# A change to a kernel

A Trainium2 kernel in Tile. Each change is traced through the code before it is run; then its result is given, and at the end why.

## The inputs

From the reference program:

~~~python
D_MODEL = 1024
BATCH = 1
SEQ = 256
DEPTH = 1
SSM_EXPAND = 2
D_INNER = SSM_EXPAND * D_MODEL
SSM_HEAD_DIM = 64
SSM_HEADS = D_INNER // SSM_HEAD_DIM
SSM_GROUPS = 4
D_STATE = 128
CONV_WIDTH = 4
SSD_CHUNK = 128
CONV_DIM = D_INNER + 2 * SSM_GROUPS * D_STATE
ATTN_HEADS = 16
KV_HEADS = 4
HEAD_DIM = 64
WINDOW = 128
N_EXPERTS = 32
TOP_K = 4
D_FF = D_MODEL
SWIGLU_LIMIT = 7.0
SWIGLU_ALPHA = 1.702
MOE_BLOCK = 256
N_BRANCHES = 2
LN_EPS = 1e-5
RMS_EPS = 1e-5
DEEPNORM_ALPHA = (2 * DEPTH) ** 0.25
DEEPNORM_BETA = (8 * DEPTH) ** -0.25
IN_SPLITS = (D_INNER, CONV_DIM, SSM_HEADS, ATTN_HEADS * HEAD_DIM, KV_HEADS * HEAD_DIM, KV_HEADS * HEAD_DIM, N_BRANCHES * D_MODEL)
IN_DIM = sum(IN_SPLITS)
V_SPLIT_INDEX = 5
kernel_name = 'hybrid_ssd_swa_moe_deepnorm'
~~~

The reference program's inputs, by name, type and shape:

~~~text
x: float32 [1, 256, 1024]
w_in: float32 [1, 1024, 8736]
conv_w: float32 [1, 4, 3072]
conv_b: float32 [1, 3072]
dt_bias: float32 [1, 32]
a_log: float32 [1, 32]
d_skip: float32 [1, 32]
ssm_norm_w: float32 [1, 2048]
w_ssm_out: float32 [1, 2048, 1024]
attn_sinks: float32 [1, 16]
w_attn_out: float32 [1, 1024, 1024]
b_gates: float32 [1, 2048]
w_mix_out: float32 [1, 1024, 1024]
ln1_g: float32 [1, 1024]
ln1_b: float32 [1, 1024]
w_router: float32 [1, 1024, 32]
b_router: float32 [1, 32]
w_gate_up: float32 [1, 32, 1024, 2048]
b_gate_up: float32 [1, 32, 2048]
w_down: float32 [1, 32, 1024, 1024]
b_down: float32 [1, 32, 1024]
ln2_g: float32 [1, 1024]
ln2_b: float32 [1, 1024]
~~~

## The kernel

This version passes the check below.

~~~python
import math
from contextlib import ExitStack
import concourse.bass as bass
import concourse.tile as tile
from concourse import mybir
from concourse._compat import with_exitstack
F = mybir.dt.float32
R = mybir.dt.float32r
I32 = mybir.dt.int32
AF = mybir.ActivationFunctionType
OP = mybir.AluOpType
AX = mybir.AxisListType
P = 128
D = 1024
NT = 256
KD = D // P
DI = 2048
NH = 32
NG = 4
NE = 32
CAP = 64
ALPHA = 2.0 ** 0.25
OFF_Z, OFF_XBC, OFF_DT, OFF_Q, OFF_K, OFF_V, OFF_G = 0, 2048, 5120, 5152, 6176, 6432, 6688
NEG = -1.0e30
NPAIR = 10
AH = 9
EXP_LN = "natural_log_exp_and_others"
EXP_TANH = "exp_and_others"
SILU = "silu_and_others"
OVER, AL = 27, 7
BIAS = 12 * 18 + 4
DT, DD, DE = 2, 4, 2
D3 = 4
L1 = 2
LG, LS = 1, 1
R1, R2 = 2.0, 2.0
SIDE = {"bank": 4, "xe": 1, "w4": 4}
TB = {"w1": 4, "w2": 3, "w4": 4}
@with_exitstack
def hybrid_layer(ctx, tc, x, w_in, conv_w, conv_b, dt_bias, a_log, d_skip, norm_w, w_ssm_out,
                 sinks, w_attn_out, b_gates, w_mix, ln1_g, ln1_b, w_router, b_router,
                 w_gate_up, b_gate_up, w_down, b_down, ln2_g, ln2_b, out, cap=CAP):
    nc = tc.nc
    ctx.enter_context(tc.manual_schedule())
    const = ctx.enter_context(tc.tile_pool(name="const", bufs=1))
    gran = ctx.enter_context(tc.tile_pool(name="gran", bufs=NPAIR))
    dram = ctx.enter_context(tc.tile_pool(name="dram", bufs=1, space=bass.MemoryType.DRAM))
    lone = ctx.enter_context(tc.tile_pool(name="lone", bufs=1))
    psum = ctx.enter_context(tc.tile_pool(name="psum", bufs=8, space=bass.MemoryType.PSUM))
    def ptile(name, dt=F):
        return gran.tile([P, 4096], dt, name=name, tag="g")
    def pair(name, dt=F):
        t = ptile(name, dt)
        return t[:, 0:2048], t[:, 2048:4096]
    def bank(name):
        return psum.tile([P, 512], F, name=name, tag="bank")
    def act(o, i, func=AF.Copy, **kw):
        return nc.scalar.activation(o, i, func, **kw)
    def tt(o, a, b, op):
        return nc.vector.tensor_tensor(o, a, b, op=op)
    def ts(o, a, s1, s2, op0, op1=None):
        if op1 is None:
            return nc.vector.tensor_scalar(o, a, s1, None, op0=op0)
        return nc.vector.tensor_scalar(o, a, s1, s2, op0=op0, op1=op1)
    def stt(o, a, s, b, op0, op1, **kw):
        return nc.vector.scalar_tensor_tensor(o, a, s, b, op0=op0, op1=op1, **kw)
    def mm(o, l, r, start, stop):
        return nc.tensor.matmul(o, l, r, start=start, stop=stop)
    def rows(ap, n, off=0):
        return bass.AP(tensor=ap.tensor, offset=ap.offset + off, ap=[[0, P], [1, n]])
    def sub_lo(lo, src, hi):
        tt(lo, src, hi.bitcast(F), OP.subtract)
    stream = []
    def add(ap, b):
        stream.append((ap, b))
    def w_cols(w, k0, nk, c0, nb):
        return w[0, k0 * P:(k0 + nk) * P, c0:c0 + nb].rearrange("(k p) n -> p k n", p=P)
    st = {"dma": 0, "split": 0, "la": 1}
    raws, splits = {}, {}
    single = lone.tile([P, 2048], F, name="single")
    ring = pair("ring")
    early, used, turn_ = {}, [-1, -1], [0]
    def load_raw(i, t):
        ap, nb = stream[i]
        t3 = t.rearrange("p (k n) -> p k n", n=nb)
        nk = 2048 // nb // len(halves(i))
        for k in range(len(halves(i))):
            nc.sync.dma_start(t3[:, k * nk:k * nk + nk], ap[:, k * nk:k * nk + nk])
        raws[i] = t
    def prefetch_raw():
        while st["dma"] < S_E:
            i = st["dma"]
            if i not in early:
                if used[turn_[0]] >= st["split"]:
                    break
                load_raw(i, ring[turn_[0]])
                used[turn_[0]] = i
                turn_[0] ^= 1
            st["dma"] += 1
    def load_early(*idx):
        for i, t in zip(idx, pair("ring")):
            early[i] = t
            load_raw(i, t)
    moe = [0]
    def prefetch(upto):
        while moe[0] < min(upto, len(stream) - S_E):
            m = moe[0]
            ap, nb = stream[S_E + m]
            t = ptile(f"w{m}").rearrange("p (k n) -> p k n", n=nb)
            last = S_E + m == len(stream) - 1
            for ks in (slice(0, 2), slice(2, 3), slice(3, 4)) if last else (slice(0, 4096 // nb),):
                nc.sync.dma_start(t[:, ks], ap[:, ks])
            raws[S_E + m] = t
            moe[0] += 1
    def halves(i):
        return [slice(0, 1024), slice(1024, 2048)] if i == 0 else [slice(0, 2048)]
    clock, due = [0], {}
    def later(d, fn):
        due.setdefault(clock[0] + d, []).append(fn)
    def run_due():
        for t in sorted(t for t in due if t <= clock[0]):
            for fn in due.pop(t):
                fn()
    def weights(i):
        prefetch_raw()
        split_ahead(i)
        prefetch_raw()
        nb = stream[i][1]
        return tuple(t.rearrange("p (k n) -> p k n", n=nb) for t in splits.pop(i))
    def expert_weights(n):
        m = n // 2
        prefetch(m + 1 + st["ahead"])
        t = raws[S_E + m]
        nk = t.shape[1] // 2
        return t[:, nk * (n % 2):nk * (n % 2) + nk].rearrange("p k (h n) -> p (k h) n", n=1024)
    def split_ahead(i):
        new = []
        while st["split"] <= min(i + st["la"], S_E - 1) and st["split"] in raws:
            j = st["split"]
            raw = raws.pop(j)
            hi, lo = pair(f"w{j}", R)
            for hs in halves(j):
                act(hi[:, hs], raw[:, hs])
                new.append((lo[:, hs], raw[:, hs], hi[:, hs]))
            splits[j] = (hi, lo)
            st["split"] += 1
        run_due()
        for lo, raw, hi in new:
            sub_lo(lo, raw, hi)
    def add_in(off, n):
        for j in range(n):
            add(w_cols(w_in, 0, 8, off + 256 * j, 256), 256)
    ORDER = ([("k", 0), ("v", 0)] + [("c", j) for j in (8, 9, 10, 11)]
             + [x_ for j in range(4) for x_ in (("q", j), ("c", 2 * j), ("c", 2 * j + 1))]
             + [("z", j) for j in range(4)] + [("g", j) for j in range(8)])
    for kind, j in ORDER:
        if kind == "z":
            for kh in range(2):
                add(w_cols(w_in, 4 * kh, 4, OFF_Z + 512 * j, 512), 512)
        else:
            off = {"c": OFF_XBC, "q": OFF_Q, "k": OFF_K, "v": OFF_V, "g": OFF_G}[kind]
            add(w_cols(w_in, 0, 8, off + 256 * j, 256), 256)
    S_AO = len(stream)
    for j in range(4):
        add(w_cols(w_attn_out, 0, 8, 256 * j, 256), 256)
    S_SO = len(stream)
    for j in range(4):
        for kh in range(2):
            add(w_cols(w_ssm_out, 8 * kh, 8, 256 * j, 256), 256)
    S_MIX = len(stream)
    for hf in range(2):
        for kh in range(2):
            add(w_cols(w_mix, 4 * kh, 4, 512 * hf, 512), 512)
    S_E = len(stream)
    slots = []
    for e in range(NE + 1):
        for kp in range(4 if e < NE else 0):
            slots.extend(("u", e, 2 * kp + j) for j in range(2))
            add(w_gate_up[0, e, 256 * kp:256 * (kp + 1)].rearrange("(p j) n -> p j n", j=2), 2048)
        for kp in range(2 if e else 0):
            slots.extend(("d", e - 1, 2 * kp + j) for j in range(2))
            add(w_down[0, e - 1, 512 * kp:512 * (kp + 1)].rearrange("(p j) n -> p j n", j=4), 1024)
    front = ExitStack()
    work = front.enter_context(tc.tile_pool(name="work", bufs=2))
    def w1(shape, name, dt=F):
        return work.tile(shape, dt, name=name, tag="w1", bufs=TB["w1"])
    def w2(shape, name):
        return work.tile(shape, F, name=name, tag="w2", bufs=TB["w2"])
    def w4(shape, name):
        return work.tile(shape, F, name=name, tag="w4", bufs=TB["w4"])
    def sm(name, n=64, dt=F):
        return work.tile([P, n], dt, name=name, bufs=1)
    def s64(name, shape=(P, 64), dt=F):
        return work.tile(list(shape), dt, name=name, tag="s64", bufs=6)
    xn3 = single.rearrange("p (c d) -> p c d", d=D)
    for c in range(2):
        nc.sync.dma_start(xn3[:, c], x[0, c * P:(c + 1) * P])
    for _ in range(2):
        prefetch_raw()
    wdt = w1([P, KD, 32], "wdt")
    nc.sync.dma_start(wdt, w_in[0, :, OFF_DT:OFF_DT + 32].rearrange("(k p) n -> p k n", p=P))
    cnat = w1([P, P], "cnat")
    nc.sync.dma_start(cnat[0:96], conv_w[0].rearrange("t (b p) -> (t b) p", p=P))
    nc.sync.dma_start(cnat[96:120], conv_b[0].rearrange("(b p) -> b p", p=P))
    dtb = work.tile([32, 1], F, name="dtb", bufs=1)
    nc.sync.dma_start(dtb, dt_bias[0].rearrange("(p o) -> p o", o=1))
    alog = sm("alog", 32)
    nc.sync.dma_start(alog, rows(a_log, 32))
    dsk = sm("dsk", 32)
    nc.sync.dma_start(dsk, rows(d_skip, 32))
    snk = sm("snk", 16)
    nc.sync.dma_start(snk, rows(sinks, 16))
    gnat = w2([16, P], "gnat")
    nc.sync.dma_start(gnat, b_gates[0].rearrange("(b p) -> b p", p=P))
    nc.scalar.preload_act_table_set(EXP_TANH)
    jp = w1([P, P], "jp")
    nc.gpsimd.iota(jp, pattern=[[1, P]], base=0, channel_multiplier=-1,
                   allow_small_or_imprecise_dtypes=True)
    ident = const.tile([P, P], F, name="ident")
    ts(ident, jp, 0.0, None, OP.is_equal)
    tle = sm("tle", P)
    ts(tle, jp, 0.0, None, OP.is_ge)
    tgt = sm("tgt", P)
    ts(tgt, jp, 0.0, None, OP.is_lt)
    slt = const.tile([P, P], F, name="slt")
    ts(slt, jp, 0.0, None, OP.is_gt)
    msk = sm("msk", 2 * P)
    ts(msk[:, 0:P], slt, NEG, None, OP.mult)
    ts(msk[:, P:2 * P], slt, 1.0, -NEG, OP.subtract, OP.mult)
    io64 = const.tile([P, 2, 64], F, name="io64")
    nc.gpsimd.iota(io64, pattern=[[0, 2], [1, 64]], base=0, channel_multiplier=0,
                   allow_small_or_imprecise_dtypes=True)
    if cap < 64:
        nc.vector.memset(io64[:, :, cap:], -5.0)
    xh, xl = (t.rearrange("p (k t) -> p k t", t=NT) for t in pair("x", R))
    xb = [bank(f"xt{kk}").rearrange("p (k c t) -> p k c t", k=2, c=2) for kk in range(4)]
    for kk in range(4):
        for k2 in range(2):
            nc.tensor.transpose(xb[kk][:, k2, 0], xn3[:, 0, (2 * kk + k2) * P:(2 * kk + k2 + 1) * P], ident)
    for kk in range(4):
        for k2 in range(2):
            nc.tensor.transpose(xb[kk][:, k2, 1], xn3[:, 1, (2 * kk + k2) * P:(2 * kk + k2 + 1) * P], ident)
        v = xb[kk].rearrange("p k c t -> p k (c t)")
        act(xh[:, 2 * kk:2 * kk + 2], v)
        sub_lo(xl[:, 2 * kk:2 * kk + 2], v, xh[:, 2 * kk:2 * kk + 2])
    tasks = []
    owed, pend = [0.0], [False]
    left = dict(SIDE)
    def need(d, when=None, **n):
        return clock[0] + d, when, n
    def done(**n):
        for k, v in n.items():
            left[k] += v
    def start(d, *gens):
        later(d, lambda: tasks.extend((t, next(t)) for t in gens))
    def advance():
        for i, (t, (at_, when, n)) in enumerate(tasks):
            if at_ > clock[0] or any(left[k] < v for k, v in n.items()) or (when and not when()):
                continue
            del tasks[i]
            for k, v in n.items():
                left[k] -= v
            try:
                tasks.insert(i, (t, next(t)))
            except StopIteration:
                pass
            return True
        return False
    def tick(end):
        clock[0] += 1
        if end:
            pend[0] = True
        else:
            run_due()
            side()
    def side():
        owed[0] = min(owed[0] + st.get("rate", 0), 4)
        while owed[0] >= 1 and advance():
            owed[0] -= 1
    def mm3(o, hi, lo, s, ah, al, first=True, last=True):
        for k in range(8):
            mm(o, hi[:, k, s], ah[:, k], first and k == 0, False)
            mm(o, hi[:, k, s], al[:, k], False, False)
        for k in range(8):
            mm(o, lo[:, k, s], ah[:, k], False, last and k == 7)
    nxt = [0]
    def take():
        nxt[0] += 1
        w = weights(nxt[0] - 1)
        if pend[0]:
            pend[0] = False
            side()
        return w
    def wstat(evac, delay=1):
        hi, lo = take()
        for b in range(2):
            o = bank("ws")[:, 0:NT]
            mm3(o, hi, lo, slice(b * P, (b + 1) * P), xh, xl)
            if delay:
                later(delay, lambda b=b, o=o: evac(b, o))
            else:
                evac(b, o)
            tick(b == 1)
    dtv, av, nega = sm("dtv"), sm("av"), sm("nega", 32)
    dtv3 = dtv.rearrange("p (c h) -> p c h", c=2)
    ccol = sm("ccol", 144)
    gcol = ccol[:, 128:144]
    dtT = w1([32, NT], "dtT")
    wdth, wdtl = w1([P, KD, 32], "wdth", R), w1([P, KD, 32], "wdtl", R)
    def dt_parts():
        act(wdth, wdt)
        sub_lo(wdtl, wdt, wdth)
    def dt_product():
        pdt = bank("pdt")
        for k in range(8):
            mm(pdt[0:32, 0:NT], wdth[:, k], xh[:, k], k == 0, False)
            mm(pdt[0:32, 0:NT], wdth[:, k], xl[:, k], False, False)
            mm(pdt[0:32, 0:NT], wdtl[:, k], xh[:, k], False, k == 7)
        pc = bank("pc")
        nc.tensor.transpose(pc[:, 0:120], cnat[0:120], ident[0:120, 0:120])
        nc.tensor.transpose(pc[:, 128:144], gnat, ident[0:16, 0:16])
        act(ccol[:, 0:120], pc[:, 0:120], scale=0.5)
        act(gcol, pc[:, 128:144], scale=0.5)
        ts(dtT, pdt[0:32, 0:NT], dtb[:, 0:1], None, OP.add)
    def dt_chain():
        pdn = bank("pdn")
        for c in range(2):
            nc.tensor.transpose(pdn[:, 32 * c:32 * c + 32], dtT[:, c * P:(c + 1) * P], ident[0:32, 0:32])
        dtr = s64("dtr")
        act(dtr, pdn[:, 0:64])
        u = s64("sp_u")
        act(u, dtr, AF.Abs)
        act(u, u, AF.Exp, scale=-1.0)
        act(nega, alog, AF.Exp)
        den = s64("sp_d")
        ts(den, u, 2.0, None, OP.add)
        nc.vector.reciprocal(den, den)
        s_ = s64("sp_s")
        tt(s_, u, den, OP.mult)
        s2 = s64("sp_s2")
        tt(s2, s_, s_, OP.mult)
        q_ = s64("sp_q")
        ts(q_, s2, 1.0 / 17.0, None, OP.mult)
        for n in (15, 13, 11, 9, 7, 5, 3):
            stt(q_, q_, 1.0 / n, s2, OP.add, OP.mult)
        stt(q_, q_, 1.0, s_, OP.add, OP.mult)
        ts(dtv, dtr, 0.0, None, OP.max)
        stt(dtv, q_, 2.0, dtv, OP.mult, OP.add)
        stt(av.rearrange("p (c h) -> p c h", c=2), dtv3, -1.0,
            nega[:, None, :].to_broadcast([P, 2, 32]), OP.mult, OP.mult)
    sz = pair("sz")
    BC = sz[1].rearrange("p (s g t) -> p s g t", s=2, g=4)
    qT, cb_t = pair("qcb")
    qT = qT.rearrange("p (b t) -> p b t", t=NT)
    xs = pair("xs")
    xd = pair("xd")
    def conv_block(blk, ps, dst):
        a = w1([P, NT], "cacc")
        w = [ccol[:, 24 * t + blk:24 * t + blk + 1] for t in range(4)]
        act(a, ps, AF.Identity, scale=w[3], bias=ccol[:, 96 + blk:97 + blk])
        def taps():
            for t in (2, 1, 0):
                n = NT - (3 - t)
                stt(a[:, 3 - t:], ps[:, 0:n], w[t], a[:, 3 - t:], OP.mult, OP.add)
        later(1, taps)
        later(2, lambda: act(dst, a, AF.Tanh))
        later(3, lambda: stt(dst, dst, 1.0, a, OP.add, OP.mult))
    def x_natural(j, xc):
        for c in range(2):
            pb = bank(f"xb{j}_{c}")
            for b in range(2):
                nc.tensor.transpose(pb[:, b * P:(b + 1) * P], xc[:, b, c * P:(c + 1) * P], ident)
            pv4 = pb[:, 0:256].rearrange("p (h d) -> p h d", d=64)
            hs = slice(4 * j, 4 * j + 4)
            cs = slice(256 * j, 256 * j + 256)
            tt(xs[c][:, cs].rearrange("p (h d) -> p h d", d=64), pv4,
               dtv3[:, c, hs].unsqueeze(2).to_broadcast([P, 4, 64]), OP.mult)
            tt(xd[c][:, cs].rearrange("p (h d) -> p h d", d=64), pv4,
               dsk[:, hs].unsqueeze(2).to_broadcast([P, 4, 64]), OP.mult)
    def conv(j):
        xc = w2([P, 2, NT], "xc") if j < 8 else None
        def ev(b, ps):
            if j >= 8:
                s, g = divmod(2 * j + b - 16, 4)
                conv_block(2 * j + b, ps, BC[:, s, g])
            else:
                conv_block(2 * j + b, ps, xc[:, b])
                if b:
                    later(5, lambda: x_natural(j, xc))
        wstat(ev, 0)
    cb_t = cb_t.rearrange("p (s g t) -> p s g t", s=4, g=4)
    Bn, cbm, c1 = cb_t[:, 0], [cb_t[:, 1], cb_t[:, 2]], cb_t[:, 3]
    eac, dte = sm("eac", 32), sm("dte", 32)
    ready = set()
    def prep():
        for c in range(2):
            yield need(1, bank=1)
            cs = slice(c * P, (c + 1) * P)
            pb = bank(f"cb{c}").rearrange("p (g t) -> p g t", g=4)
            for g in range(4):
                mm(pb[:, g], BC[:, 0, g, cs], BC[:, 1, g, cs], True, True)
            tt(cbm[c], pb, tle[:, None, :].to_broadcast([P, 4, P]), OP.mult)
            done(bank=1)
        yield need(1, bank=1)
        pb = bank("bnat").rearrange("p (g t) -> p g t", g=4)
        for g in range(4):
            nc.tensor.transpose(pb[:, g], BC[:, 0, g, 0:P], ident)
        act(Bn, pb)
        act(c1, BC[:, 1, :, P:2 * P])
        done(bank=1)
    acn = sm("acn")
    accd = dram.tile([64, P], F, name="accd")
    def decays():
        pa = bank("pacum")
        for c in range(2):
            mm(pa[:, 32 * c:32 * c + 32], tle, av[:, 32 * c:32 * c + 32], True, True)
        mm(pa[:, 64:96], tgt, av[:, 0:32], True, True)
        act(acn, pa[:, 0:64])
        act(eac, pa[:, 32:64], AF.Exp)
        act(dte, pa[:, 64:96], AF.Exp)
    def decay_rows():
        pr = bank("acT")
        nc.tensor.transpose(pr[0:64, 0:P], acn, ident)
        acT = w1([64, P], "acT")
        act(acT, pr[0:64, 0:P])
        nc.scalar.dma_start(accd, acT)
    def ssd(c, g):
        gcs = slice(512 * g, 512 * g + 512)
        yield need(0, w4=1, xe=1 - c)
        E = w4([P, 8, P], "E")
        r = 32 * c + 8 * g
        nc.gpsimd.dma_start(E, accd[r:r + 8].unsqueeze(0).to_broadcast([P, 8, P]))
        if c == 0:
            xe = w2([P, 512], "xe")
            nc.gpsimd.tensor_tensor(xe.rearrange("p (h d) -> p h d", d=64),
                                    xs[0][:, gcs].rearrange("p (h d) -> p h d", d=64),
                                    dte[:, 8 * g:8 * g + 8].unsqueeze(2).to_broadcast([P, 8, 64]), op=OP.mult)
        yield need(DE)
        for h in range(8):
            ts(E[:, h], E[:, h], acn[:, r + h:r + h + 1], 0.0, OP.subtract, OP.min)
        later(1, lambda: act(E, E, AF.Exp))
        later(2, lambda: tt(E, E, cbm[c][:, g, None, :].to_broadcast([P, 8, P]), OP.mult))
        yield need(1, (lambda: g in ready) if c else None, bank=1)
        if c == 0:
            pst = bank(f"st{g}")
            mm(pst, Bn[:, g], xe, True, True)
        else:
            po = bank(f"yo{g}")
            mm(po, c1[:, g], xs[0][:, gcs], True, True)
            def ev():
                tt(po.rearrange("p (h d) -> p h d", d=64), po.rearrange("p (h d) -> p h d", d=64),
                   eac[:, 8 * g:8 * g + 8].unsqueeze(2).to_broadcast([P, 8, 64]), OP.mult)
                tt(xd[1][:, gcs], po, xd[1][:, gcs], OP.add)
                done(bank=1)
            later(1, ev)
        yield need(2, bank=1)
        py = bank(f"yd{c}{g}")
        for h in range(8):
            mm(py[:, 64 * h:64 * h + 64], E[:, h], xs[c][:, 512 * g + 64 * h:512 * g + 64 * h + 64], True, True)
        def add_y():
            tt(xd[c][:, gcs], py, xd[c][:, gcs], OP.add)
            done(bank=1, w4=1)
            print("ALLOC", "ssd", c, g, nxt[0]); ready.add((c, g))
            if c == 0:
                act(xs[0][:, gcs], pst)
                later(1, lambda: ready.add(g))
                done(bank=1, xe=1)
        later(1, add_y)
    kv_t = single
    kT = kv_t[:, 0:1024].rearrange("p (s b t) -> p s b t", s=2, b=2)
    vn = kv_t[:, 1024:1536].rearrange("p (c n) -> p c n", c=2)
    att = {}
    def attention(kv, b):
        ns = 1 + b
        nk = ns * P
        srcs = [1, 0] if b else [0]
        yield need(0, bank=2, w4=1)
        sc = w4([P, 4, 256], "sc")
        pbs = [bank(f"s{kv}{b}{par}").rearrange("p (h n) -> p h n", h=2) for par in range(2)]
        for pr in range(2):
            for i, src in enumerate(srcs):
                for par in range(2):
                    rs = slice(64 * par, 64 * par + 64)
                    mm(pbs[par][:, pr, i * P:(i + 1) * P], qT[rs, 2 * kv + pr, b * P:(b + 1) * P],
                       kT[rs, (kv + par) % 2, kv // 2, src * P:(src + 1) * P], True, True)
        mx, es, sums = [work.tile([P, 4], F, name=n, bufs=4) for n in ("mx", "es", "sums")]
        def masked():
            for par in range(2):
                stt(sc[:, 2 * par:2 * par + 2, 0:nk], pbs[par][:, :, 0:nk], 0.125,
                    msk[:, None, 0:nk].to_broadcast([P, 2, nk]), OP.mult, OP.add)
            sv = snk[:, 4 * kv:4 * kv + 4].rearrange("p (a b) -> p b a", b=2)
            nc.vector.tensor_reduce(mx, sc[:, :, 0:nk], op=OP.max, axis=AX.X)
            mx2 = mx.rearrange("p (b a) -> p b a", b=2)
            tt(mx2, mx2, sv, OP.max)
            tt(es.rearrange("p (b a) -> p b a", b=2), sv, mx2, OP.subtract)
            ts(mx, mx, -1.0, None, OP.mult)
            done(bank=2)
        later(1, masked)
        yield need(2)
        for h in range(4):
            act(sc[:, h, 0:nk], sc[:, h, 0:nk], AF.Exp, bias=mx[:, h:h + 1], accum_out=sums[:, h:h + 1])
        act(es, es, AF.Exp)
        def scaled():
            tt(sums, sums, es, OP.add)
            nc.vector.reciprocal(sums, sums)
            nc.gpsimd.tensor_tensor(sc[:, :, 0:nk], sc[:, :, 0:nk],
                                    sums.unsqueeze(2).to_broadcast([P, 4, nk]), op=OP.mult)
        later(1, scaled)
        yield need(D3, bank=ns)
        pts = []
        for i in range(ns):
            pb = bank(f"pt{kv}{b}{i}").rearrange("p (h t) -> p h t", h=4)
            for h in range(4):
                nc.tensor.transpose(pb[:, h], sc[:, h, i * P:(i + 1) * P], ident)
            def ev(i=i, pb=pb):
                pt = sc.rearrange("p h n -> p (h n)")[:, 512 * i:512 * i + 512].rearrange("p (h t) -> p h t", h=4)
                act(pt, pb)
                pts.append(pt)
                done(bank=1)
            later(1, ev)
        yield need(2, bank=1)
        if "h" not in att:
            att["h"], att["l"] = (t.rearrange("p (b t) -> p b t", t=NT) for t in pair("att", R))
        po = bank(f"ao{kv}{b}")[:, 0:256].rearrange("p (r t) -> p r t", r=2)
        for i, src in enumerate(srcs):
            for par in range(2):
                mm(po[64 * par:64 * par + 64], vn[:, src, 64 * kv:64 * kv + 64], pts[i][:, 2 * par:2 * par + 2],
                   i == 0, i == ns - 1)
        oh = att["h"][:, 2 * kv:2 * kv + 2, b * P:(b + 1) * P]
        ol = att["l"][:, 2 * kv:2 * kv + 2, b * P:(b + 1) * P]
        def parts_():
            print("ALLOC", "attn", kv, b, nxt[0])
            act(oh, po)
            sub_lo(ol, po, oh)
            done(bank=1, w4=1)
        later(1, parts_)
    def rstd(dst, var, n, scale, eps, tag):
        v, y, t = [work.tile([P, n], F, name=x_ + tag, tag=x_, bufs=2) for x_ in ("rs_v", "rs_y", "rs_t")]
        ts(v, var, scale, eps, OP.mult, OP.add)
        act(y, v, AF.Ln)
        act(y, y, AF.Exp, scale=-0.5)
        def newton():
            tt(t, y, y, OP.mult)
            tt(t, t, v, OP.mult)
            ts(t, t, -0.5, 1.5, OP.mult, OP.add)
            tt(dst, y, t, OP.mult)
        return newton
    ss, rst = sm("ss", 8), sm("rst", 8)
    yT = {}
    def gated():
        for g in range(4):
            for c in range(2):
                yield need(0, lambda: (c, g) in ready and ("z", g) in ready)
                v, w, k = xd[c][:, 512 * g:512 * g + 512], sz[c][:, 512 * g:512 * g + 512], 4 * c + g
                stt(v, v, 0.5, w, OP.mult, OP.mult)
                later(1, lambda v=v, w=w, k=k: act(w, v, AF.Square, accum_out=ss[:, k:k + 1]))
        yield need(1)
        nwb = sz[0]
        nc.scalar.dma_start(nwb, rows(norm_w, DI))
        nc.scalar.preload_act_table_set(EXP_LN)
        rstd(rst, ss, 8, 1.0 / 512, 1e-5, "z")()
        nc.scalar.preload_act_table_set(EXP_TANH)
        yield need(1)
        for g in range(4):
            gcs = slice(512 * g, 512 * g + 512)
            if g % 2 == 0:
                print("ALLOC yt", nxt[0]); yT[g // 2] = [t.rearrange("p (b t) -> p b t", t=NT) for t in pair(f"yt{g}", R)]
            for c in range(2):
                stt(xd[c][:, gcs], xd[c][:, gcs], rst[:, 4 * c + g:4 * c + g + 1], nwb[:, gcs], OP.mult, OP.mult)
            for c in range(2):
                yield need(1, bank=1)
                pb = bank(f"yt{g}{c}").rearrange("p (b t) -> p b t", b=4)
                for b in range(4):
                    nc.tensor.transpose(pb[:, b], xd[c][:, 512 * g + b * P:512 * g + (b + 1) * P], ident)
                bs, cs = slice(4 * (g % 2), 4 * (g % 2) + 4), slice(c * P, (c + 1) * P)
                yh, yl = (t[:, bs, cs] for t in yT[g // 2])
                def ev(yh=yh, yl=yl, pb=pb):
                    act(yh, pb)
                    sub_lo(yl, pb, yh)
                    done(bank=1)
                later(1, ev)
        print("ALLOC", "gatedend", nxt[0]); load_early(S_MIX, S_MIX+1)
        prefetch(1)
    def mix_loads():
        xr = single.rearrange("p (c d) -> p c d", d=D)
        nc.sync.dma_start(xr, x[0].rearrange("(c p) d -> p c d", p=P))
        lnc = [w4([P, D], n) for n in ("lng", "lnb")]
        nc.sync.dma_start(lnc[0], rows(ln1_g, D))
        nc.sync.dma_start(lnc[1], rows(ln1_b, D))
        wr3 = w1([P, 8, 32], "wr")
        nc.sync.dma_start(wr3, w_router[0].rearrange("(k p) e -> p k e", p=P))
        br = w1([P, 32], "br")
        nc.sync.dma_start(br, rows(b_router, 32))
        return xr, lnc, wr3, br
    mixin = []
    st["la"], st["rate"] = L1, R1
    gts = []
    def part_dt():
        dt_product()
        later(1, dt_chain)
        later(DD, decays)
        later(DD + 1, decay_rows)
    for kind, j in ORDER:
        if kind == "c":
            conv(j)
            if j == 11:
                start(3, prep())
            elif j < 8 and j % 2:
                start(5, ssd(0, j // 2), ssd(1, j // 2))
        elif kind == "q":
            wstat(lambda b, ps, j=j: act(qT[:, 2 * j + b], ps))
            start(2, attention(j, 0), attention(j, 1))
        elif kind == "k":
            def ev(b, ps):
                act(kT[:, 0, b], ps)
                nc.vector.tensor_copy(kT[0:64, 1, b], ps[64:128])
                nc.vector.tensor_copy(kT[64:128, 1, b], ps[0:64])
            later(1, dt_parts)
            wstat(ev)
            later(DT, part_dt)
        elif kind == "g":
            if j == 0:
                st["la"] = LG
                gts.extend(t.rearrange("p (b t) -> p b t", t=NT) for t in pair("gate"))
            if j == 2:
                mixin.extend(mix_loads())
            def ev(b, ps, j=j):
                act(gts[j // 4][:, 2 * (j % 4) + b], ps, AF.Tanh, scale=0.5,
                    bias=gcol[:, 2 * j + b:2 * j + b + 1])
            wstat(ev)
        elif kind == "v":
            hi, lo = take()
            pv = bank("pv").rearrange("p (c n) -> p c n", c=2)
            for c in range(2):
                cs = slice(c * P, (c + 1) * P)
                for k in range(8):
                    mm(pv[:, c], xh[:, k, cs], hi[:, k], k == 0, False)
                    mm(pv[:, c], xl[:, k, cs], hi[:, k], False, False)
                    mm(pv[:, c], xh[:, k, cs], lo[:, k], False, k == 7)
                if c:
                    later(1, lambda: act(vn, pv))
                tick(c == 1)
        else:
            if j == 0:
                st["rate"] = R2
                start(0, gated())
            pz = [bank(f"z{j}_{c}") for c in range(2)]
            for kh in range(2):
                hi, lo = take()
                for c in range(2):
                    cs = slice(c * P, (c + 1) * P)
                    for k in range(4):
                        kk = 4 * kh + k
                        mm(pz[c], xh[:, kk, cs], hi[:, k], kk == 0, False)
                        mm(pz[c], xh[:, kk, cs], lo[:, k], False, False)
                        mm(pz[c], xl[:, kk, cs], hi[:, k], False, kk == 7)
                    if kh:
                        def ev(c=c, j=j, pz=pz):
                            v = sz[c][:, 512 * j:512 * j + 512]
                            act(v, pz[c], AF.Tanh, scale=0.5)
                            stt(v, v, 1.0, pz[c], OP.add, OP.mult)
                        later(1, ev)
                    tick(c == 1)
            later(2, lambda j=j: ready.add(("z", j)))
    bgn = [w4([32, D], f"bgn{i}") for i in range(2)]
    for i in range(2):
        nc.sync.dma_start(bgn[i], b_gate_up[0, :, D * i:D * i + D])
    mrg = gts[1]
    for n in range(4):
        hi, lo = take()
        for b in range(2):
            ps = bank(f"ya{n}{b}")[:, 0:NT]
            mm3(ps, hi, lo, slice(b * P, (b + 1) * P), att["h"], att["l"])
            later(1, lambda ps=ps, blk=2 * n + b: stt(mrg[:, blk], gts[1][:, blk], 1.0, ps, OP.add, OP.mult))
            tick(b == 1)
    bgu = const.tile([P, 16, 32], F, name="bgu")
    def bias_cols():
        pg = bank("pgu")
        for b in range(16):
            o = 512 * (b // 4 % 2) + b % 4
            nc.tensor.transpose(pg[:, 32 * b:32 * b + 32], bgn[b // 8][:, o:o + 509:4], ident[0:32, 0:32])
        pg3 = pg.rearrange("p (b e) -> p b e", e=32)
        act(bgu[:, 0:8], pg3[:, 0:8])
        ts(bgu[:, 8:16], pg3[:, 8:16], 1.0, None, OP.add)
    mh, ml = (t.rearrange("p (b t) -> p b t", t=NT) for t in pair("m", R))
    def merge(blk, ps):
        t = w1([P, NT], "mg")
        stt(t, gts[0][:, blk], 1.0, ps, OP.add, OP.mult)
        tt(mrg[:, blk], mrg[:, blk], t, OP.add)
        act(mh[:, blk], mrg[:, blk], scale=0.5)
        stt(ml[:, blk], mrg[:, blk], 0.5, mh[:, blk].bitcast(F), OP.mult, OP.subtract)
    st["la"] = LS
    for n in range(4):
        if n == 1:
            prefetch(2)
            nc.scalar.preload_act_table_set(EXP_LN)
        ps = [bank(f"yss{n}{b}")[:, 0:NT] for b in range(2)]
        for kh in range(2):
            hi, lo = take()
            if n == 3 and kh == 1:
                st["la"] = 2
            for b in range(2):
                mm3(ps[b], hi, lo, slice(b * P, (b + 1) * P), *yT[kh], kh == 0, kh == 1)
                if kh:
                    later(1, lambda b=b, n=n, ps=ps: merge(2 * n + b, ps[b]))
                tick(b == 1)
            if n == 0 and kh == 0:
                bias_cols()
    wm = []
    pm = [[bank(f"mix{c}{hf}") for hf in range(2)] for c in range(2)]
    def mix(c, q):
        hf, kh = divmod(q, 2)
        while len(wm) <= q:
            wm.append(take())
        hi, lo = wm[q]
        cs = slice(c * P, (c + 1) * P)
        for k in range(4):
            kk = 4 * kh + k
            mm(pm[c][hf], mh[:, kk, cs], hi[:, k], kk == 0, False)
            mm(pm[c][hf], mh[:, kk, cs], lo[:, k], False, False)
            mm(pm[c][hf], ml[:, kk, cs], hi[:, k], False, kk == 7)
    xr, lnc, wr3, br = mixin
    bst = work.tile([P, 2, 2, 6], F, name="bst", bufs=1)
    def resid(c, hf):
        hs = slice(512 * hf, 512 * hf + 512)
        stt(xr[:, c, hs], xr[:, c, hs], ALPHA, pm[c][hf], OP.mult, OP.add)
        nc.vector.bn_stats(bst[:, c, hf], xr[:, c, hs])
    hn = xr
    hT = [None, None]
    po = [[None, None], [None, None]]
    gw = const.tile([P, 2, 32], F, name="gw")
    posm = const.tile([P, 2, 32], F, name="posm")
    ia = const.tile([P, P], F, name="ia")
    ones = const.tile([P, P], F, name="ones")
    lg, mk = (const.tile([P, 2, 32], F, name=n) for n in ("lg", "mk"))
    nm, sw = (const.tile([P, 2], F, name=n) for n in ("nm", "sw"))
    rp, ex = s64("rp").rearrange("p (c e) -> p c e", c=2), gw
    t8 = s64("t8")[:, 0:16].rearrange("p (c e) -> p c e", c=2)
    ts(ia, ident, ALPHA, None, OP.mult)
    nc.vector.memset(ones, 1.0)
    def norm_scale(bs, tag):
        mv = work.tile([P, 2], F, name="mv" + tag, tag="mv", bufs=2)
        nc.vector.bn_aggr(mv, bs)
        r = work.tile([P, 1], F, name="rr" + tag, tag="rr", bufs=2)
        newton = rstd(r, mv[:, 1:2], 1, 1.0, 1e-5, tag)
        return lambda: newton() or (mv[:, 0:1], r)
    def norm_half(dst, src, mean, r, gb, hs):
        stt(dst, src, mean, gb[0][:, hs], OP.subtract, OP.mult)
        stt(dst, dst, r, gb[1][:, hs], OP.mult, OP.add)
    def norm(dst, src, bs, gb, tag):
        mean, r = norm_scale(bs, tag)()
        for hf in range(2):
            hs = slice(512 * hf, 512 * hf + 512)
            norm_half(dst[:, hs], src[hf], mean, r, gb, hs)
    def turn(c):
        hT[c] = w4([P, 8, P], f"hT{c}")
        for k4 in range(2):
            pb = bank(f"ht{c}{k4}").rearrange("p (k t) -> p k t", k=4)
            for k in range(4):
                nc.tensor.transpose(pb[:, k], hn[:, c, (4 * k4 + k) * P:(4 * k4 + k + 1) * P], ident)
            act(hT[c][:, 4 * k4:4 * k4 + 4], pb)
    pl = [None, None]
    def logits(c):
        pl[c] = bank(f"lg{c}")[:, 0:32]
        for k in range(8):
            mm(pl[c], hT[c][:, k], wr3[:, k], k == 0, k == 7)
    def top(c):
        tt(lg[:, c], pl[c], br, OP.add)
        nc.vector.max(t8[:, c], lg[:, c])
        ts(nm[:, c:c + 1], t8[:, c, 0:1], -1.0, None, OP.mult)
        nc.vector.memset(t8[:, c, 4:8], 3.0e38)
        nc.vector.match_replace(rp[:, c], t8[:, c], lg[:, c], -3.0e38)
        ts(mk[:, c], rp[:, c], -2.9e38, None, OP.is_le)
    pp = bank("pos").rearrange("p (c e) -> p c e", e=32)
    G2 = const.tile([P, 2, 2, 64], F, name="G2")
    def place(c):
        mm(pp[:, c], slt, mk[:, c], c == 0, True)
        stt(posm[:, c], pp[:, c], 1.0, mk[:, c], OP.add, OP.mult)
        ts(posm[:, c], posm[:, c], -1.0, None, OP.add)
    def one_hot(j, c):
        tt(G2[:, c], io64, posm[:, c, 2 * j:2 * j + 2].unsqueeze(2).to_broadcast([P, 2, 64]), OP.is_equal)
    def soft(c):
        act(ex[:, c], lg[:, c], AF.Exp, bias=nm[:, c:c + 1])
        stt(ex[:, c], ex[:, c], 1.0, mk[:, c], OP.mult, OP.mult, accum_out=sw[:, c:c + 1])
        nc.vector.reciprocal(sw[:, c:c + 1], sw[:, c:c + 1])
        ts(gw[:, c], ex[:, c], sw[:, c:c + 1], None, OP.mult)
    def residual(c):
        for hf in range(2):
            po[c][hf] = bank(f"out{c}{hf}")
            hs = slice(512 * hf, 512 * hf + 512)
            mm(po[c][hf], ia, hn[:, c, hs], True, False)
    def first_norm(c):
        norm(hn[:, c], [xr[:, c, 0:512], xr[:, c, 512:1024]], bst[:, c].rearrange("p a b -> p (a b)"), lnc, f"l1{c}")
    run_due()
    st["la"] = 4
    split_ahead(S_MIX)
    prefetch(4)
    mix(0, 0)
    mix(0, 1)
    resid(0, 0)
    prefetch(5)
    mix(1, 0)
    prefetch(6)
    mix(1, 1)
    resid(1, 0)
    prefetch(7)
    mix(0, 2)
    mix(0, 3)
    resid(0, 1)
    mix(1, 2)
    first_norm(0)
    mix(1, 3)
    resid(1, 1)
    prefetch(10)
    turn(0)
    first_norm(1)
    logits(0)
    residual(0)
    top(0)
    turn(1)
    place(0)
    one_hot(0, 0)
    logits(1)
    mm(pp[:, 1], ones, mk[:, 0], True, False)
    residual(1)
    top(1)
    place(1)
    one_hot(0, 1)
    nxt_moe = nxt[0]
    assert nxt_moe == S_E
    cnt = const.tile([1, 1], F, name="cnt")
    cnti = const.tile([1, 1], I32, name="cnti")
    gwT, bd = [], []
    def count_rows():
        mm(pp[:, 2], ones, mk[:, 0], True, False)
        mm(pp[:, 2], ones, mk[:, 1], False, True)
        nc.vector.tensor_reduce(cnt, pp[0:1, 2], op=OP.max, axis=AX.X)
        nc.vector.tensor_copy(cnti, cnt)
    def load_bd():
        bd.append(mo.tile([32, D], F, name="bd", bufs=1))
        nc.gpsimd.dma_start(bd[0], b_down[0])
    def gates_turned(n):
        pgt = bank("gwT")
        for c in range(2):
            nc.tensor.transpose(pgt[0:32, c * P:(c + 1) * P], gw[:, c], ident)
        gwT.append(mo.tile([P, NT], F, name="S", bufs=2))
        at(n + 1, lambda: act(gwT[0][0:32], pgt[0:32, 0:NT]))
    def bias_down():
        for c in range(2):
            for hf in range(2):
                mm(po[c][hf], gwT[0][0:32, c * P:(c + 1) * P], bd[0][:, 512 * hf:512 * hf + 512], False, False)
    front.close()
    mo = ctx.enter_context(tc.tile_pool(name="mo", bufs=2))
    more = ctx.enter_context(tc.tile_pool(name="more", bufs=2))
    st["ahead"] = AH
    XG, acts, hgs = {}, {}, {}
    events = {}
    def at(n, fn, pre=True):
        events.setdefault((n, pre), []).append(fn)
    def fire(n, pre):
        for fn in events.pop((n, pre), []):
            fn()
    def gather(n, j):
        if n is not None:
            one_hot(j, 0)
            one_hot(j, 1)
        XG[j] = more.tile([P, 2, 8, 64], F, name=f"xg{j}", tag="xg")
        def unit(kq, n):
            pb = bank(f"xg{j}{kq}").rearrange("p (q n) -> p q n", q=4)
            for k in range(4):
                o = 256 * (2 * kq + k // 2) + k % 2
                for c in range(2):
                    mm(pb[:, k], hn[:, c, o:o + 255:2], G2[:, c], c == 0, c == 1)
            ev = lambda: act(XG[j][:, :, 4 * kq:4 * kq + 4].rearrange("p e q s -> p q e s"),
                             pb.rearrange("p q (e s) -> p q e s", e=2))
            ev() if n is None else at(n + 1, ev)
        for kq, o in enumerate((1, 4)):
            if n is None:
                unit(kq, None)
            else:
                at(n + o, lambda kq=kq, o=o: unit(kq, n + o), pre=False)
    def done_u(n, e, banks):
        gu, T = [], []
        def evac():
            for hf in range(2):
                t = mo.tile([P, 512], F, name="gu", bufs=2)
                if hf:
                    nc.vector.tensor_copy(t, banks[hf])
                else:
                    act(t, banks[hf])
                gu.append(t)
        def turned():
            g = mo.tile([P, 8, 64], F, name="hg", bufs=1)
            t = mo.tile([P, 8, 64], F, name="hl", bufs=1)
            for hf in range(2):
                pb = bank(f"tu{e}{hf}").rearrange("p (b s) -> p b s", b=4)
                for b in range(4):
                    nc.tensor.transpose(pb[:, b], gu[hf][:, b:b + 509:4], ident)
                bs = slice(4 * hf, 4 * hf + 4)
                tt(g[:, bs], pb[:, :, 0:64], bgu[:, 4 * hf:4 * hf + 4, e:e + 1].to_broadcast([P, 4, 64]), OP.add)
                tt(t[:, bs], pb[:, :, 64:128],
                   bgu[:, 8 + 4 * hf:12 + 4 * hf, e:e + 1].to_broadcast([P, 4, 64]), OP.add)
            ts(g, g, 7.0, None, OP.min)
            ts(t, t, 8.0, -6.0, OP.min, OP.max)
            T.extend((g, t))
        def gated_unit():
            g, t = T
            act(g, g, AF.Silu, scale=1.702)
            a = mo.tile([P, 8, 64], F, name="ac", bufs=2)
            stt(a, g, 1.0 / 1.702, t, OP.mult, OP.mult)
            acts[e] = a
            if e == NE - 1:
                nc.scalar.preload_act_table_set(EXP_LN)
        if e == OVER:
            evac()
            turned()
            gated_unit()
            overflow()
        else:
            at(n + 1, evac)
            at(n + 1, turned, pre=False)
            at(n + 2, gated_unit, pre=False)
    def scale_rows(n, e):
        gg = [mo.tile([P, 2, 64], F, name="gg", bufs=2) for c in range(2)]
        S = mo.tile([P, NT], F, name="S", bufs=2)
        for c in range(2):
            ts(gg[c], io64, posm[:, c, e:e + 1], gw[:, c, e:e + 1], OP.is_equal, OP.mult)
        def f():
            pb = bank(f"S{e}")[:, 0:NT]
            for c in range(2):
                nc.tensor.transpose(pb[:, c * P:(c + 1) * P], gg[c], ident)
            at(n + 2, lambda: act(S, pb))
        at(n + 1, f, pre=False)
        return S
    def done_d(n, e, b_, S):
        y = mo.tile([P, 512], F, name="y", bufs=2)
        last = e == NE - 1
        def f():
            for c in range(2):
                for hf in range(2):
                    rs = slice(64 * hf, 64 * hf + 64)
                    mm(po[c][hf], S[rs, c * P:(c + 1) * P], y[rs], False, last)
        if last:
            act(y, b_)
            f()
        else:
            at(n + 1, lambda: act(y, b_))
            at(n + 1, f, pre=False)
    def overflow():
        ns = (NT - cap) // 2
        def half(t, *shape):
            n = math.prod(shape)
            dims = " ".join("abc"[:len(shape)])
            return t[:, 0:n].rearrange(f"p ({dims}) -> p {dims}", **dict(zip("abc", shape)))
        tx, tg = pair("oxsg")
        tr, te = pair("oraw")
        xg, sg, raw, ev = half(tx, 2, 8, ns), half(tg, 2, 8, ns), half(tr, 2, 1024), half(te, 2, 1024)
        aa = xg
        bk = [bank(f"obk{i}") for i in range(4)]
        ios = half(tx[:, 16 * ns:], 2, ns)
        gs = half(tg[:, 16 * ns:], 2, 2, ns)
        Ss = half(mo.tile([P, 512], F, name="y", bufs=2), 2, NT)
        nc.gpsimd.iota(ios, pattern=[[ns, 2], [1, ns]], base=cap, channel_multiplier=0,
                       allow_small_or_imprecise_dtypes=True)
        def big(w, c0, lhs, e):
            for kp in range(4):
                if w is w_down:
                    rows_ = w[0, e, 512 * (kp // 2):512 * (kp // 2) + 512].rearrange("(p j) n -> p j n", j=4)
                    rows_ = rows_[:, 2 * (kp % 2):2 * (kp % 2) + 2]
                else:
                    rows_ = w[0, e, 256 * kp:256 * (kp + 1), c0:c0 + 1024].rearrange("(k p) n -> p k n", p=P)
                nc.gpsimd.dma_start(raw, rows_)
                for k in range(2):
                    for s in range(2):
                        for hf in range(2):
                            mm(bk[2 * s + hf][0:ns], lhs[:, s, 2 * kp + k], raw[:, k, 512 * hf:512 * hf + 512],
                               kp == 0 and k == 0, kp == 3 and k == 1)
            for s in range(2):
                for hf in range(2):
                    act(ev[0:ns, s, 512 * hf:512 * hf + 512], bk[2 * s + hf][0:ns])
        def flip(o, e, bias):
            for s in range(2):
                for b4 in range(2):
                    pb = bk[2 * s + b4][:, 0:4 * ns].rearrange("p (k n) -> p k n", n=ns)
                    for b in range(4):
                        f = 512 * b4 + b
                        nc.tensor.transpose(pb[:, b], ev[0:ns, s, f:f + 509:4], ident[0:ns, 0:ns])
                    tt(o[:, s, 4 * b4:4 * b4 + 4], pb,
                       bgu[:, bias + 4 * b4:bias + 4 * b4 + 4, e:e + 1].to_broadcast([P, 4, ns]), OP.add)
        def one_expert(e):
            for s in range(2):
                for c in range(2):
                    ts(gs[:, 0, c], ios[:, s], posm[:, c, e:e + 1], None, OP.is_equal)
                    ts(gs[:, 1, c], gs[:, 0, c], gw[:, c, e:e + 1], None, OP.mult)
                for k4 in range(2):
                    pb = bk[k4][:, 0:4 * ns].rearrange("p (k n) -> p k n", n=ns)
                    for k in range(4):
                        kk = slice((4 * k4 + k) * P, (4 * k4 + k + 1) * P)
                        for c in range(2):
                            mm(pb[:, k], hn[:, c, kk], gs[:, 0, c], c == 0, c == 1)
                    act(xg[:, s, 4 * k4:4 * k4 + 4], pb)
                for c in range(2):
                    nc.tensor.transpose(bk[2][0:ns, c * P:(c + 1) * P], gs[:, 1, c], ident)
                act(Ss[0:ns, s], bk[2][0:ns, 0:NT])
            big(w_gate_up, 0, xg, e)
            flip(sg, e, 0)
            ts(sg, sg, 7.0, None, OP.min)
            act(sg, sg, AF.Silu, scale=1.702)
            big(w_gate_up, 1024, xg, e)
            flip(aa, e, 8)
            ts(aa, aa, 8.0, -6.0, OP.min, OP.max)
            ts(sg, sg, 1.0 / 1.702, None, OP.mult)
            tt(aa, aa, sg, OP.mult)
            big(w_down, 0, aa, e)
            for s in range(2):
                for c in range(2):
                    for hf in range(2):
                        mm(po[c][hf], Ss[0:ns, s, c * P:(c + 1) * P], ev[0:ns, s, 512 * hf:512 * hf + 512],
                           False, False)
        cv = nc.values_load(cnti[0:1, 0:1], min_val=0, max_val=NT,
                            engines=[mybir.EngineType.Activation, mybir.EngineType.PE,
                                     mybir.EngineType.DVE, mybir.EngineType.Pool])
        with tc.If(cv > cap):
            for e in range(NE):
                one_expert(e)
    gather(None, 0)
    at(0, lambda: (soft(0), soft(1), nc.scalar.preload_act_table_set(SILU)), pre=False)
    at(4, count_rows, pre=False)
    at(BIAS - 40, load_bd, pre=False)
    at(BIAS, lambda: gates_turned(BIAS), pre=False)
    at(BIAS + 2, bias_down, pre=False)
    cur = None
    for n, (kind, e, kp) in enumerate(slots):
        fire(n, True)
        if kp == 0:
            cur = [bank(f"{kind}{e}{hf}") for hf in range(2 if kind == "u" else 1)]
            if kind == "u" and e % 2 and e + 1 < NE:
                gather(n, e // 2 + 1)
            if kind == "d":
                S = scale_rows(n, e)
            if kind == "u" and e == OVER - 2:
                st["ahead"] = AL
        w = expert_weights(n)
        if kind == "u":
            for hf in range(2):
                for h_ in range(2):
                    mm(cur[hf][64 * h_:64 * h_ + 64], XG[e // 2][:, e % 2, kp], w[:, h_, 512 * hf:512 * hf + 512],
                       kp == 0, kp == 7)
        else:
            for j in range(2):
                for hf in range(2):
                    mm(cur[0][64 * hf:64 * hf + 64], acts[e][:, 2 * kp + j], w[:, j, 512 * hf:512 * hf + 512],
                       kp == 0 and j == 0, kp == 3 and j == 1)
        fire(n, False)
        if kind == "u" and kp == 7:
            done_u(n, e, cur)
        elif kind == "d" and kp == 3:
            done_d(n, e, cur[0], S)
    lnd, res = (t.rearrange("p (s d) -> p s d", d=D) for t in pair("lnd"))
    lnd = [lnd[:, 0], lnd[:, 1]]
    nc.sync.dma_start(lnd[0], rows(ln2_g, D))
    nc.sync.dma_start(lnd[1], rows(ln2_b, D))
    work = mo
    bs = mo.tile([P, 2, 2, 6], F, name="bs2", bufs=1)
    scale = []
    for c in range(2):
        for hf in range(2):
            nc.vector.bn_stats(bs[:, c, hf], po[c][hf])
        scale.append(norm_scale(bs[:, c].rearrange("p a b -> p (a b)"), f"l2{c}"))
    for c in range(2):
        scale[c] = scale[c]()
        for hf in range(2):
            hs = slice(512 * hf, 512 * hf + 512)
            norm_half(res[:, c, hs], po[c][hf], *scale[c], lnd, hs)
            nc.sync.dma_start(out[0, c * P:(c + 1) * P, hs], res[:, c, hs])
_INS = ['x', 'w_in', 'conv_w', 'conv_b', 'dt_bias', 'a_log', 'd_skip', 'ssm_norm_w', 'w_ssm_out', 'attn_sinks',
        'w_attn_out', 'b_gates', 'w_mix_out', 'ln1_g', 'ln1_b', 'w_router', 'b_router', 'w_gate_up', 'b_gate_up',
        'w_down', 'b_down', 'ln2_g', 'ln2_b']
_OUTS = [((1, 256, 1024), 'float32')]
def kernel(**inputs):
    import numpy as _np
    import concourse.bacc as _bacc
    import concourse.tile as _tile
    from concourse import mybir as _mybir
    from concourse.bass_utils import run_bass_kernel_spmd as _run
    nc = _bacc.Bacc("TRN2", target_bir_lowering=False, num_devices=1)
    arrays, args = {}, []
    for name in _INS:
        a = _np.ascontiguousarray(inputs[name])
        arrays[f"in_{name}_dram"] = a
        args.append(nc.dram_tensor(f"in_{name}_dram", a.shape, _mybir.dt.from_np(a.dtype), kind="ExternalInput").ap())
    for i, (shape, dtype) in enumerate(_OUTS):
        dt = _mybir.dt.from_np(_np.dtype(dtype))
        args.append(nc.dram_tensor(f"out_{i}_dram", shape, dt, kind="ExternalOutput").ap())
    with _tile.TileContext(nc) as tc:
        hybrid_layer(tc, *args)
    r = _run(nc, [arrays], core_ids=[0])
    got = tuple(r.results[0][f"out_{i}_dram"] for i in range(len(_OUTS)))
    return got[0]
~~~

## The check

Each version is built for the chip and then run in the instruction-level simulator with its race detector on. The run must end, and the outputs must be finite and agree with the reference within bounds. A version can fail by a data race, a semaphore race, a deadlock, NaN or inf, wrong values, a read of memory that it has not written, or a refusal by the build. The simulator fills memory that was never written with NaN and refuses most reads of bytes that still belong to an earlier tile. Tile gives a tile its slot at its first write; tiles of one tag take their slots in the order in which the code first writes them, while other ready work may be reordered; a deadlock over slots is found when the kernel is built. The race detector takes semaphore waits and drains, with what follows from them, as order. Queue order serves between TensorE's matmuls and transposes, except in the row-tile case below; on another engine it does not order a compute instruction's write after an earlier compute instruction's read, whatever the distance. It also counts as data races, when nothing orders them, two engines on one PSUM bank and 32-partition quadrant, reads included; two matmuls from different row tiles of one tiling mode into one bank and quadrant; and two Pool instructions in which different Q7 cores both read or both write the same 16 partitions, the cores being counted from each operand's start partition. A wait on an engine's compute instruction covers its earlier compute instructions. Most reads of SBUF or PSUM bytes last written under another tensor's name are refused, padding included.

## Change 1, to the kernel above

~~~diff
--- before.py
+++ after.py
@@ -408,7 +408,7 @@
         act(Bn, pb)
         act(c1, BC[:, 1, :, P:2 * P])
         done(bank=1)
-    acn = sm("acn")
+    acn, acneg = sm("acn"), sm("acneg")
     accd = dram.tile([64, P], F, name="accd")
     def decays():
         pa = bank("pacum")
@@ -416,6 +416,7 @@
             mm(pa[:, 32 * c:32 * c + 32], tle, av[:, 32 * c:32 * c + 32], True, True)
         mm(pa[:, 64:96], tgt, av[:, 0:32], True, True)
         act(acn, pa[:, 0:64])
+        ts(acneg, acn, -1.0, None, OP.mult)
         act(eac, pa[:, 32:64], AF.Exp)
         act(dte, pa[:, 64:96], AF.Exp)
     def decay_rows():
@@ -437,9 +438,8 @@
                                     dte[:, 8 * g:8 * g + 8].unsqueeze(2).to_broadcast([P, 8, 64]), op=OP.mult)
         yield need(DE)
         for h in range(8):
-            ts(E[:, h], E[:, h], acn[:, r + h:r + h + 1], 0.0, OP.subtract, OP.min)
-        later(1, lambda: act(E, E, AF.Exp))
-        later(2, lambda: tt(E, E, cbm[c][:, g, None, :].to_broadcast([P, 8, P]), OP.mult))
+            act(E[:, h], E[:, h], AF.Exp, bias=acneg[:, r + h:r + h + 1])
+        later(1, lambda: stt(E, E, 1.0, cbm[c][:, g, None, :].to_broadcast([P, 8, P]), OP.min, OP.mult))
         yield need(1, (lambda: g in ready) if c else None, bank=1)
         if c == 0:
             pst = bank(f"st{g}")
@@ -696,9 +696,11 @@
             nc.scalar.preload_act_table_set(EXP_LN)
         ps = [bank(f"yss{n}{b}")[:, 0:NT] for b in range(2)]
         for kh in range(2):
+            if n == 3 and kh == 1:
+                st["la"] = 2
             hi, lo = take()
             if n == 3 and kh == 1:
-                st["la"] = 2
+                prefetch(3)
             for b in range(2):
                 mm3(ps[b], hi, lo, slice(b * P, (b + 1) * P), *yT[kh], kh == 0, kh == 1)
                 if kh:
~~~

### Trace

1. Hunks in order.
 - `acneg = sm("acneg")`: a new [128,64] fp32 tile, 256 B per partition, its own tag.
 - `decays`: a VectorE negation of `acn` into `acneg`.
 - `ssd`: eight VectorE subtract/min are replaced by eight ScalarE Exp with bias `acneg[:, r+h]`; one stt (min 1, times `cbm`) replaces Exp at +1 and multiply at +2.
 - Last yss trip: `st["la"] = 2` moves before `take()`, and `prefetch(3)` comes after it. Tag "g", ten slots.

2. Space, bytes per partition.
 - `gran` 163840, `lone` 8192.
 - `const`: 2560 (five of 512) + 2048 + 1024 (four of 256) + 1024 + about 128 = 6784.
 - `work`: w1 4096, w2 6144, w4 16384, s64 1536, sm tiles 4192, mx/es/sums 384, rs_* 192, bst 96, mv/rr 128 = 33152.
 - Sum 211968; with `acneg` 212224. The Trainium skill's SBUF page gives 224 − 16, about 208 KiB usable, that is about 212,800. About 600 B remain. Phase two replaces `work` with `mo` and `more`, about 32 KB, and does not grow.

3. Is `acneg` written before its first read? `ts(acneg, acn, ...)` is traced in `decays`, due DD = 4 ticks after `part_dt`. The first ssd starts five ticks after conv 1, many products later. All 64 columns are written; r + h runs from 0 to 63. Written once, under one name, so Tile's tracked dependency from VectorE to ScalarE orders it.

4. Operands. The bias is [128,1] fp32 in SBUF, a form ScalarE accepts. The stt has two SBUF inputs, both at partition 0, and an immediate 1.0; `cbm[c][:, g, None, :]` broadcast to [P,8,P] is the shape that the old tt took.

5. Does any reader of E now come too early? With the Exps at clock t, the stt falls due at t+1. The st/yo step is at least t+1, then `need(2)` puts the yd matmuls at t+3 or later, and `run_due` precedes `side()`. So the stt is traced before the matmuls. `cbm`: prep starts three ticks after conv 11 and has written both chunks about three ticks later; q0, c0 and c1 take six ticks before the five-tick delay even begins. `cbm` is written first.

6. Values. Old: exp(min(a_t − a_s, 0))·cbm. New: min(exp(a_t − a_s), 1)·cbm. They are equal for either sign. For t < s the exponent is positive and might pass 88, so Exp could give +inf in E; the stt then makes min(inf, 1) = 1 and the `tle` zero in `cbm` gives 0. No inf times 0 forms, because min comes first. Whether decay sums reach 88 depends on inputs not printed; the printed check demands finite outputs.

7. Slots at the end of yss. Before n = 3, kh = 1 the live tiles are gate, yt0, yt2, m, second ring, ring, w0, w1, split S_MIX−2, split S_MIX−1: ten. The kh = 0 matmuls are the last readers of both S_MIX−2 and `yT[0]`. So two slots free up.
 - `take()` with la = 2 splits up to min(S_MIX−1+2, S_E−1) = S_MIX+1. Both raws were placed by `load_early`, so two tiles take the two slots. Ten are live again.

8. Does `prefetch(3)` then wait for a later reader? The new w2 is an eleventh. The second ring held only S_MIX and S_MIX+1, whose last readers are the `act` and `sub_lo` just traced; `prefetch_raw` rotates only the original `ring`. So the second ring's slot passes to w2 without needing the coming matmuls. S_MIX+2 and +3 were loaded into `ring` during the take of S_MIX−2, ahead of w2 on the SP queue.

9. Afterwards: the last matmuls free yt2 and S_MIX−1; `split_ahead(S_MIX)` takes two slots for S_MIX+2 and +3. Ring and gate then die after the subtractions and merges. `prefetch(4)` gives m, four splits, w0–w3: nine. `prefetch(5)` ten; 6 and 7 follow mix(1,0) and mix(1,1), each freeing one split; `prefetch(10)` follows m and the last splits. No cycle arises.

10. ScalarE order: the extra Exps belong to the set that `EXP_TANH` names, and `EXP_LN` covers Exp too. PSUM use and the `bank`/`w4` counters are untouched.

11. Weighing: slots, order and space close. The riskiest new access is w2's write into the second ring's slot, closed by `sub_lo(lo, raw, hi)` for S_MIX+1 preceding it. What remains is a transient inf in E, clamped by `OP.min`. The forecast is a pass.

Verdict before the run: it passes the check (chance of passing: 69 in 100).

### Result

The version produced NaN or inf.

~~~text
NonfiniteError: dt.float32@E_1215_set+768:[[1024, 128], [1, 128]]_acted has 4 nonfinite elements, 0.0244140625%
~~~

## Trying a fix

The message names an instruction output on `E_1215_set`, offset 768, shape 128 by 128: 6·128, so `E[:, 6]`. Four of its 16384 elements are nonfinite, the 0.0244140625% printed. Its writer in the changed code is likely the line `act(E[:, h], E[:, h], AF.Exp, bias=acneg[:, r + h:r + h + 1])`. The cumulative sums in `acn` fall with time, so for t < s the exponent a_t − a_s is positive, and past about 88 Exp overflows fp32. Step 6 allowed this inf because the later `OP.min` and `cbm` hide it, but the check refuses the Exp's own output. A repair must bound the argument before Exp. Since min(a_t, a_s) − a_s = min(a_t − a_s, 0), one broadcast minimum suffices, keeping the bias form. The Exps into `eac` and `dte` take nonpositive sums and need nothing.

~~~diff
--- before.py
+++ after.py
@@ -438,4 +438,5 @@
                                     dte[:, 8 * g:8 * g + 8].unsqueeze(2).to_broadcast([P, 8, 64]), op=OP.mult)
         yield need(DE)
+        tt(E, E, acn[:, r:r + 8].unsqueeze(2).to_broadcast([P, 8, P]), OP.min)
         for h in range(8):
             act(E[:, h], E[:, h], AF.Exp, bias=acneg[:, r + h:r + h + 1])
~~~

After the minimum every exponent is at most zero, so each Exp lies between 0 and about 1, and the later `OP.min` is harmless. The new operation needs no tile or bank; both inputs start at partition 0, and Tile orders it after the load of `E` and before the Exps. The build already accepted the slots and space. A race or wrong value in the later `prefetch(3)` part could still have been hidden, but that order reads sound, so a pass is likely. Chance of passing: 90 in 100.

The patched version passed the check.

The run confirms the repair: with the exponent bounded before Exp, the check passes, the moved `st["la"] = 2` and `prefetch(3)` included; it was not run on a chip. The patch cures the fault. It gives back a part of the change: one VectorE minimum over all of `E` returns before the Exps. `OP.min` with 1.0 in the later stt is now all but idle. The moved lines were not tested alone.

## Why change 1 failed

The deciding rule is in the printed check: "NaN or inf" is a failure in its own right, and it applies to an intermediate tile. Before the change, `OP.subtract, OP.min` stood ahead of Exp.

On a chip (not run), the failing version's stt takes min with 1.0 before multiplying by the zero from `tle`, so +inf or a large saturated value should leave a correct zero.

The trace in hindsight. Step 6 went wrong. It found the mechanism, "Exp could give +inf in E", then dismissed it on "the printed check demands finite outputs". The printed check also lists "NaN or inf" among the failures without limiting it to outputs.

The step also left the size of the exponent to inputs not printed. The values are indeed not shown, but the sign is fixed by the `-1.0` in `av`, and a sum runs over up to 127 steps of one chunk. Large positive exponents were thus to be reckoned with. Step 11 repeated the dismissal as "a transient inf in E, clamped".

The byte sums of step 2 recount to 211968 and 212224, and the slot accounting of steps 7 and 9 agrees with the code; the patched version keeps the moved lines. One detail of step 8 is off without harm: S_MIX+2 is loaded into `ring` already during the take of S_MIX−3, because S_MIX and S_MIX+1 are skipped as early and the half that held S_MIX−2 is free by then; S_MIX+3 waits for the take of S_MIX−2. Both are still ahead of w2.

To carry over. When a change moves a min or max from before an Exp to after it, bound the exponent over masked elements too: under this check an inf stored in an intermediate tile fails even if the next instruction clamps it.
